# Buffer placement and residual accumulation in the output projection: the `ul` staging pool, tile buffer counts, the scheduler's latency table and `out_pass`

A Trainium2 kernel in Tile, reviewed for correctness before it was run.

## The reference

~~~python
import math
import jax
import jax.numpy as jnp
from jax import lax
import numpy as np
D_MODEL = 2048
BATCH = 1
SEQ = 512
DEPTH = 1
CTX_LEN = 256
GRID_W = 64
D_MIX = D_MODEL
D_GDN = D_MIX // 2
D_RWKV = D_MIX - D_GDN
GDN_HEAD = 128
GDN_HEADS = D_GDN // GDN_HEAD
RWKV_HEAD = 64
RWKV_HEADS = D_RWKV // RWKV_HEAD
CONV_K = 5
CHUNK = 64
LORA_W = 96
LORA_A = 96
EPS = 1e-6
GN_EPS = 64e-5
GDN_COLS = 4 * D_GDN + 4 * GDN_HEADS
RWKV_SHIFT_COLS = 3 * D_RWKV + 2 * LORA_W + 2 * LORA_A
RWKV_COLS = RWKV_SHIFT_COLS + D_RWKV
IN_COLS = GDN_COLS + RWKV_COLS
kernel_name = "hybrid_gdn_rwkv7_prefix_dit_layer"
def rmsnorm(x, g):
    xf = x.astype(jnp.float32)
    y = xf * lax.rsqrt(jnp.mean(xf * xf, axis=-1, keepdims=True) + EPS)
    return (y * g.astype(jnp.float32)).astype(x.dtype)
def l2norm(t):
    return t * lax.rsqrt(jnp.sum(t * t, axis=-1, keepdims=True) + EPS)
def flip_seq(t, d):
    return t if d == 0 else t[:, ::-1]
def centred_dwconv(x, w):
    return lax.conv_general_dilated(
        x, w[:, None, :].astype(x.dtype), window_strides=(1,),
        padding=[(CONV_K // 2, CONV_K // 2)],
        dimension_numbers=('NWC', 'WIO', 'NWC'), feature_group_count=x.shape[-1])
def q_shift_grid(x):
    b, n, ch = x.shape
    rows = n // GRID_W
    q = ch // 4
    p = jnp.pad(x.reshape(b, rows, GRID_W, ch), ((0, 0), (1, 1), (1, 1), (0, 0)))
    left = p[:, 1:-1, :-2, :q]
    right = p[:, 1:-1, 2:, q:2 * q]
    up = p[:, :-2, 1:-1, 2 * q:3 * q]
    down = p[:, 2:, 1:-1, 3 * q:]
    return jnp.concatenate([left, right, up, down], axis=-1).reshape(b, n, ch)
def shift_1d(x):
    h = x.shape[-1] // 2
    p = jnp.pad(x, ((0, 0), (1, 1), (0, 0)))
    return jnp.concatenate([p[:, :-2, :h], p[:, 2:, h:]], axis=-1)
def gated_delta_chunked(q, k, v, beta, g, s0):
    b, n, h, dk = q.shape
    dv = v.shape[-1]
    nc = n // CHUNK
    def chunk(t):
        t = jnp.moveaxis(t, 2, 1)
        return t.reshape((b, h, nc, CHUNK) + t.shape[3:])
    q, k, v, beta, g = (chunk(t) for t in (q, k, v, beta, g))
    g = jnp.cumsum(g, axis=-1)
    idx = jnp.arange(CHUNK)
    tril = idx[:, None] >= idx[None, :]
    strict = idx[:, None] > idx[None, :]
    decay = jnp.exp(jnp.where(tril, g[..., :, None] - g[..., None, :], -jnp.inf))
    kb = k * beta[..., None]
    lmat = jnp.where(strict, jnp.einsum('bhncd,bhnsd->bhncs', kb, k) * decay, 0.0)
    eye = jnp.eye(CHUNK, dtype=jnp.float32)
    tmat = lax.linalg.triangular_solve(eye + lmat, jnp.broadcast_to(eye, lmat.shape),
                                       left_side=True, lower=True, unit_diagonal=True)
    u = tmat @ (v * beta[..., None])
    wk = tmat @ (kb * jnp.exp(g)[..., None])
    attn = jnp.where(tril, jnp.einsum('bhncd,bhnsd->bhncs', q, k) * decay, 0.0)
    g_last = g[..., -1]
    k_tail = k * jnp.exp(g_last[..., None] - g)[..., None]
    q_head = q * jnp.exp(g)[..., None]
    def step(state, inp):
        u_i, wk_i, attn_i, q_i, k_i, gl_i = inp
        v_new = u_i - wk_i @ state
        o_i = q_i @ state + attn_i @ v_new
        state = state * jnp.exp(gl_i)[..., None, None] + jnp.einsum('bhcd,bhce->bhde', k_i, v_new)
        return state, o_i
    xs = tuple(jnp.moveaxis(t, 2, 0) for t in (u, wk, attn, q_head, k_tail, g_last))
    state, o = lax.scan(step, s0, xs)
    o = jnp.moveaxis(o, 0, 2).reshape(b, h, n, dv)
    return jnp.moveaxis(o, 1, 2), state
def gdn_prep(u, conv_w, a_log, dt_bias):
    b, n, _ = u.shape
    qkv = jax.nn.silu(centred_dwconv(u[..., :3 * D_GDN], conv_w)).astype(jnp.float32)
    qkv = qkv.reshape(b, n, 3, GDN_HEADS, GDN_HEAD)
    q = l2norm(qkv[:, :, 0]) * (GDN_HEAD ** -0.5)
    k = l2norm(qkv[:, :, 1])
    v = qkv[:, :, 2]
    z = u[..., 3 * D_GDN:4 * D_GDN]
    gates = u[..., 4 * D_GDN:].astype(jnp.float32).reshape(b, n, 2, 2, GDN_HEADS)
    g = -jnp.exp(a_log) * jax.nn.softplus(gates[:, :, 0] + dt_bias)
    beta = jax.nn.sigmoid(gates[:, :, 1])
    return q, k, v, z, g, beta
def gdn_output(o, z, norm_g):
    b, n = o.shape[:2]
    y = rmsnorm(o, norm_g).reshape(b, n, D_GDN) * jax.nn.silu(z.astype(jnp.float32))
    return y.astype(z.dtype)
def gdn_mixer(u_ctx, u_lat, conv_w, a_log, dt_bias, norm_g):
    streams = (gdn_prep(u_ctx, conv_w, a_log, dt_bias), gdn_prep(u_lat, conv_w, a_log, dt_bias))
    b = u_lat.shape[0]
    outs = [jnp.zeros_like(s[2]) for s in streams]
    for d in range(2):
        state = jnp.zeros((b, GDN_HEADS, GDN_HEAD, GDN_HEAD), jnp.float32)
        for i, (q, k, v, z, g, beta) in enumerate(streams):
            o, state = gated_delta_chunked(flip_seq(q, d), flip_seq(k, d), flip_seq(v, d),
                                           flip_seq(beta[:, :, d], d), flip_seq(g[:, :, d], d), state)
            outs[i] = outs[i] + flip_seq(o, d)
    return (gdn_output(outs[0], streams[0][3], norm_g), gdn_output(outs[1], streams[1][3], norm_g))
def rwkv_heads(t):
    return t.reshape(t.shape[:-1] + (RWKV_HEADS, RWKV_HEAD))
def rwkv_prep(u, shifted, mu, w0, w_up, a0, a_up, k_k, k_a):
    b, n, _ = u.shape
    xs = u[..., :RWKV_SHIFT_COLS]
    xs = (xs + mu * (shifted - xs)).astype(jnp.float32)
    r = xs[..., :D_RWKV]
    k = xs[..., D_RWKV:2 * D_RWKV]
    v = xs[..., 2 * D_RWKV:3 * D_RWKV]
    lo = 3 * D_RWKV
    wd = xs[..., lo:lo + 2 * LORA_W].reshape(b, n, 2, LORA_W)
    ad = xs[..., lo + 2 * LORA_W:].reshape(b, n, 2, LORA_A)
    w_log = -jax.nn.softplus(-(w0 + jnp.einsum('bndr,drc->bndc', jnp.tanh(wd), w_up))) - 0.5
    decay = jnp.exp(-jnp.exp(w_log))
    a = jax.nn.sigmoid(a0 + jnp.einsum('bndr,drc->bndc', ad, a_up))
    kk = l2norm(rwkv_heads(k * k_k))
    k_dir = k[:, :, None] * (1.0 + (a - 1.0) * k_a)
    z = u[..., RWKV_SHIFT_COLS:]
    return rwkv_heads(r), rwkv_heads(v), kk, rwkv_heads(decay), rwkv_heads(a), rwkv_heads(k_dir), z
def rwkv7_scan(r, w, k, v, kk, b_vec, s0):
    def step(state, inp):
        r_t, w_t, k_t, v_t, kk_t, b_t = inp
        sa = -jnp.einsum('bhvk,bhk->bhv', state, kk_t)
        state = (state * w_t[:, :, None, :] + sa[..., None] * b_t[:, :, None, :]
                 + v_t[..., None] * k_t[:, :, None, :])
        return state, jnp.einsum('bhvk,bhk->bhv', state, r_t)
    xs = tuple(jnp.moveaxis(t, 1, 0) for t in (r, w, k, v, kk, b_vec))
    state, o = lax.scan(step, s0, xs)
    return jnp.moveaxis(o, 0, 1), state
def rwkv_output(o, bonus, z, gn_g, gn_b):
    b, n = o.shape[:2]
    mu = jnp.mean(o, axis=-1, keepdims=True)
    var = jnp.mean(jnp.square(o - mu), axis=-1, keepdims=True)
    y = ((o - mu) * lax.rsqrt(var + GN_EPS)).reshape(b, n, D_RWKV) * gn_g + gn_b
    y = (y + bonus.reshape(b, n, D_RWKV)) * jax.nn.silu(z.astype(jnp.float32))
    return y.astype(z.dtype)
def rwkv_mixer(u_ctx, u_lat, mu, w0, w_up, a0, a_up, k_k, k_a, r_k, gn_g, gn_b):
    streams = (
        rwkv_prep(u_ctx, shift_1d(u_ctx[..., :RWKV_SHIFT_COLS]), mu, w0, w_up, a0, a_up, k_k, k_a),
        rwkv_prep(u_lat, q_shift_grid(u_lat[..., :RWKV_SHIFT_COLS]), mu, w0, w_up, a0, a_up, k_k, k_a),
    )
    b = u_lat.shape[0]
    outs = [jnp.zeros_like(s[0]) for s in streams]
    bonus = [jnp.zeros_like(s[0]) for s in streams]
    for d in range(2):
        state = jnp.zeros((b, RWKV_HEADS, RWKV_HEAD, RWKV_HEAD), jnp.float32)
        for i, (r, v, kk, decay, a, k_dir, z) in enumerate(streams):
            k_d = k_dir[:, :, d]
            o, state = rwkv7_scan(flip_seq(r, d), flip_seq(decay[:, :, d], d), flip_seq(k_d, d),
                                  flip_seq(v, d), flip_seq(kk, d), flip_seq(kk * a[:, :, d], d), state)
            outs[i] = outs[i] + flip_seq(o, d)
            bonus[i] = bonus[i] + jnp.sum(r * k_d * r_k, axis=-1, keepdims=True) * v
    return (rwkv_output(outs[0], bonus[0], streams[0][6], gn_g, gn_b),
            rwkv_output(outs[1], bonus[1], streams[1][6], gn_g, gn_b))
def setup_inputs(seed: int = 0) -> dict:
    key = jax.random.key(seed)
    ks = jax.random.split(key, 24)
    f32 = jnp.float32
    def nrm(k, shape, s):
        return s * jax.random.normal(k, shape, f32)
    dt = jnp.exp(jax.random.uniform(ks[9], (DEPTH, 2, GDN_HEADS), f32, math.log(1e-3), math.log(1e-1)))
    return {
        "x": nrm(ks[0], (BATCH, SEQ, D_MODEL), 1.0),
        "c": nrm(ks[1], (BATCH, D_MODEL), 1.0),
        "ctx": nrm(ks[2], (BATCH, CTX_LEN, D_MODEL), 1.0),
        "c_ctx": nrm(ks[3], (D_MODEL,), 1.0),
        "w_ada": nrm(ks[4], (DEPTH, D_MODEL, 3 * D_MODEL), 0.5 * D_MODEL ** -0.5),
        "b_ada": nrm(ks[5], (DEPTH, 3 * D_MODEL), 0.02),
        "norm_g": 1.0 + nrm(ks[6], (DEPTH, D_MODEL), 0.02),
        "w_in": nrm(ks[7], (DEPTH, D_MODEL, IN_COLS), D_MODEL ** -0.5),
        "gdn_conv_w": nrm(ks[8], (DEPTH, CONV_K, 3 * D_GDN), CONV_K ** -0.5),
        "gdn_a_log": jnp.log(jax.random.uniform(ks[10], (DEPTH, 2, GDN_HEADS), f32, 1.0, 16.0)),
        "gdn_dt_bias": dt + jnp.log(-jnp.expm1(-dt)),
        "gdn_norm_g": 1.0 + nrm(ks[11], (DEPTH, GDN_HEAD), 0.02),
        "rwkv_mu": jax.random.uniform(ks[12], (DEPTH, RWKV_SHIFT_COLS), f32),
        "rwkv_w0": jax.random.uniform(ks[13], (DEPTH, 2, D_RWKV), f32, -4.0, 1.0),
        "rwkv_w_up": nrm(ks[14], (DEPTH, 2, LORA_W, D_RWKV), 0.5 * LORA_W ** -0.5),
        "rwkv_a0": nrm(ks[15], (DEPTH, 2, D_RWKV), 0.5),
        "rwkv_a_up": nrm(ks[16], (DEPTH, 2, LORA_A, D_RWKV), 0.5 * LORA_A ** -0.5),
        "rwkv_k_k": 0.85 + nrm(ks[17], (DEPTH, D_RWKV), 0.05),
        "rwkv_k_a": 1.0 + nrm(ks[18], (DEPTH, D_RWKV), 0.05),
        "rwkv_r_k": nrm(ks[19], (DEPTH, RWKV_HEADS, RWKV_HEAD), 0.1),
        "rwkv_gn_g": 1.0 + nrm(ks[20], (DEPTH, D_RWKV), 0.02),
        "rwkv_gn_b": nrm(ks[21], (DEPTH, D_RWKV), 0.02),
        "w_out": nrm(ks[22], (DEPTH, D_MIX, D_MODEL), D_MIX ** -0.5),
        "final_norm_g": 1.0 + nrm(ks[23], (D_MODEL,), 0.02),
    }
def reference(x, c, ctx, c_ctx, w_ada, b_ada, norm_g, w_in, gdn_conv_w, gdn_a_log, gdn_dt_bias,
              gdn_norm_g, rwkv_mu, rwkv_w0, rwkv_w_up, rwkv_a0, rwkv_a_up, rwkv_k_k, rwkv_k_a,
              rwkv_r_k, rwkv_gn_g, rwkv_gn_b, w_out, final_norm_g):
    for layer in range(DEPTH):
        shift, scale, gate = jnp.split(jax.nn.silu(c) @ w_ada[layer] + b_ada[layer], 3, axis=-1)
        shift_c, scale_c, gate_c = jnp.split(jax.nn.silu(c_ctx) @ w_ada[layer] + b_ada[layer], 3, axis=-1)
        h = rmsnorm(x, norm_g[layer]) * (1.0 + scale[:, None]) + shift[:, None]
        hc = rmsnorm(ctx, norm_g[layer]) * (1.0 + scale_c) + shift_c
        u = h @ w_in[layer]
        uc = hc @ w_in[layer]
        ya_c, ya = gdn_mixer(uc[..., :GDN_COLS], u[..., :GDN_COLS], gdn_conv_w[layer],
                             gdn_a_log[layer], gdn_dt_bias[layer], gdn_norm_g[layer])
        yb_c, yb = rwkv_mixer(uc[..., GDN_COLS:], u[..., GDN_COLS:], rwkv_mu[layer], rwkv_w0[layer],
                              rwkv_w_up[layer], rwkv_a0[layer], rwkv_a_up[layer], rwkv_k_k[layer],
                              rwkv_k_a[layer], rwkv_r_k[layer], rwkv_gn_g[layer], rwkv_gn_b[layer])
        if layer + 1 < DEPTH:
            ctx = ctx + gate_c * (jnp.concatenate([ya_c, yb_c], axis=-1) @ w_out[layer])
        x = x + gate[:, None] * (jnp.concatenate([ya, yb], axis=-1) @ w_out[layer])
    return rmsnorm(x, final_norm_g)
_first_inputs = setup_inputs
def setup_inputs(seed=0):
    import zlib
    import numpy as np
    out = dict(_first_inputs(seed))
    spreads = {}
    factors = {'c_ctx': 26.08,
     'b_ada': 3.068,
     'norm_g': 7.446,
     'gdn_norm_g': 64.0,
     'rwkv_w_up': 53.504,
     'rwkv_k_k': 64.0,
     'rwkv_k_a': 5.387,
     'rwkv_gn_g': 64.0,
     'rwkv_gn_b': 64.0,
     'final_norm_g': 8.167,
     'ctx': 8.0,
     'gdn_conv_w': 7.118,
     'gdn_a_log': 8.0,
     'gdn_dt_bias': 8.0,
     'rwkv_w0': 8.0}
    for name, (base, spread) in spreads.items():
        noise = np.random.default_rng([zlib.crc32(name.encode()), seed]).standard_normal(out[name].shape)
        drawn = base * np.exp(spread * noise) if base else spread * noise
        out[name] = jnp.asarray(drawn.astype(out[name].dtype))
    for name, factor in factors.items():
        out[name] = (out[name] * factor).astype(out[name].dtype)
    return out
_narrow_inputs = setup_inputs
def setup_inputs(seed=0):
    out = dict(_narrow_inputs(seed))
    wider = {'gdn_norm_g': 12.0,
     'rwkv_k_k': 12.0,
     'rwkv_gn_g': 12.0,
     'rwkv_gn_b': 12.0,
     'final_norm_g': 3.19}
    for name, times in wider.items():
        mean = out[name].mean()
        out[name] = (mean + times * (out[name] - mean)).astype(out[name].dtype)
    return out
_drawn_inputs = setup_inputs
def setup_inputs(seed=0):
    import zlib
    import numpy as np
    out = dict(_drawn_inputs(seed))
    spreads = {}
    factors = {'rwkv_k_k': 2.792, 'rwkv_gn_g': 2.848, 'rwkv_gn_b': 2.695, 'gdn_norm_g': 2.681}
    for name, (base, spread) in spreads.items():
        noise = np.random.default_rng([zlib.crc32(name.encode()), seed]).standard_normal(out[name].shape)
        drawn = base * np.exp(spread * noise) if base else spread * noise
        out[name] = jnp.asarray(drawn.astype(out[name].dtype))
    for name, factor in factors.items():
        out[name] = (out[name] * factor).astype(out[name].dtype)
    return out
~~~

## The kernel before

This version passed the check below.

Parts that the change does not touch are left out, as marked.

~~~python
import heapq
import numpy as np
import concourse.bass as bass
import concourse.tile as tile
from concourse import mybir
F32 = mybir.dt.float32
F32R = mybir.dt.float32r
BF16 = mybir.dt.bfloat16
AF = mybir.ActivationFunctionType
ALU = mybir.AluOpType
PSUM = bass.MemoryType.PSUM
DRAM = bass.MemoryType.DRAM
P = 128
DM = 2048
KT = DM // P
SEQ = 512
CTX = 256
NSLOT = 8
EPS = 1e-6
GN_EPS = 64e-5
CDEC = 0.6065306597126334
HEADS = 8
SB = 48
KA = 12
CST = {}
# ... lines 26 to 31 left out
NCST = _off
NCST_KEEP, NCST_M = CST["mz0"][0], CST["ones"][0]
PAR = {}
# ... lines 35 to 40 left out
NPAR = _off
NPAR_F = PAR["bgt"][0]
def constants():
# ... lines 44 to 50 left out
    s, t = r % 64, np.arange(64)[None, :]
    put("ident", np.eye(P))
    put("bd", same)
    put("mz0", np.concatenate([t > s, t >= s, t > s], 1))
# ... lines 55 to 70 left out
KV = ["Gk", "Gv", "Rk", "Rv"]
JOBS = ["Gq", "Gk", "Gv", "Gz", "Rr", "Rk", "Rv", "Rz"]
def layout(inp):
    def rows(a, w=P):
        return np.asarray(a).reshape(-1, w).T
    f = {k: np.asarray(v) for k, v in inp.items()}
    xt = np.concatenate([f["x"][0], f["ctx"][0]], 0).T.reshape(KT, P, SEQ + CTX).transpose(1, 0, 2)
    wa = f["w_ada"][0].reshape(2, 8, P, 3, KT, P)
    wada = np.concatenate([wa[:, :, :, 1::-1].transpose(4, 0, 2, 1, 3, 5).reshape(32, P, KT * P),
# ... lines 80 to 116 left out
    arrays = {
        "xt": xt, "wada": wada, "wl": wl.reshape(4, P, 4 * 416),
        "win": win.reshape(64, P, KT * P), "wout": wout,
        "wup": wup.reshape(NSLOT, 96, 512), "par": par, "adt": adt, "cst": constants(),
    }
    return {k: np.ascontiguousarray(v) for k, v in arrays.items()}
H64 = (slice(0, 64), slice(64, 128))
SHAPES = {"xt": (P, KT, 768), "wada": (48, P, 2048), "wl": (4, P, 1664), "win": (64, P, 2048),
          "wout": (4 * KT, P, 512), "wup": (NSLOT, 96, 512), "par": (P, NPAR), "adt": (1, 32), "cst": (P, NCST)}
LAT = {"VV": 127, "VA": 128, "VG": 155, "VT": 149, "VS": 110, "AV": 142, "AA": 140, "AG": 125, "AT": 164, "AS": 110,
       "GG": 97, "GV": 60, "GA": 75, "GT": 120, "GS": 110, "TV": 196, "TA": 197, "TG": 224, "TS": 200,
       "ST": 2000, "SV": 600, "SA": 600, "SG": 600}
OWN = {"V": 120, "A": 148, "G": 107}
EXTRA = {"V": 93, "A": 70, "G": 48, "T": 50, "S": 50, "P": 0}
HAM, WARM = 10240 / 3, 3060
class View:
    def __init__(self, tile, ap, path):
        self.t, self.g, self.path = tile, ap, path
    shape = property(lambda s: s.g.shape)
    dtype = property(lambda s: s.t.dtype)
    def __getitem__(self, k):
        return View(self.t, self.g[k], self.path + ((0, k),))
# ... lines 139 to 145 left out
    def real(self):
        x, sh = self.t.slot.ap, self.t.shape
        assert x is not None, (self.t.pool.name, self.t.key, self.t.order)
        if self.t.pool.space != DRAM:
            x = x[0:sh[0], 0:int(np.prod(sh[1:]))]
# ... lines 151 to 199 left out
class VPool:
# ... lines 201 to 203 left out
    def tile(self, shape, dtype=F32, tag=None, bufs=1, name=None):
# ... lines 205 to 207 left out
        bufs = self.rec.cfg.get("bufs", {}).get(f"{self.name}.{key}", bufs)
        if key not in self.tags:
            self.tags[key] = [bufs, [], 0, 0, shape, dtype, name]
        e = self.tags[key]
# ... lines 212 to 219 left out
        return View(t, self.rec.proto(shape), ())
    def release(self):
        self.rec.pool_op("close", self)
class Op:
    __slots__ = ("eng", "fn", "args", "kw", "npred", "succ", "ready", "dur", "tiles", "need", "prio", "idx", "src",
                 "end", "ps", "bytes", "key", "hold", "rows", "passes", "sync", "pos", "load", "fill", "bun", "cells", "cls", "lock")
    def clone(self):
        o = Op()
# ... lines 228 to 232 left out
class Rec:
# ... lines 234 to 242 left out
    def proto(self, shape):
        shape = tuple(shape)
        if shape not in self.protos:
            self.protos[shape] = self.scratch.dram_tensor(f"p{len(self.protos)}", shape, F32, kind="ExternalInput").ap()
# ... lines 247 to 615 left out
    def emit(self, order):
        for s, o in order:
            if o.eng == "P":
# ... lines 619 to 625 left out
                p.real = self.tc.alloc_tile_pool(name=p.name, bufs=1, **kw)
                for k, t in p.tags.items():
                    for q, sl in enumerate(t[1]):
                        sl.ap = p.real.tile(list(t[4]), t[5], name=f"{t[6]}_{q}")
# ... lines 630 to 645 left out
class Mix:
    LANE = {"VO": 0, "Ktok": 0, "bonus": 0, "Z": 1, "KQ": 1, "KR": 1, "SV": 1, "Dd": 1}
# ... lines 648 to 659 left out
    def tl(self, shape, tag, bufs=1, dt=F32):
        pool = self.k.lane[self.ln][self.LANE[tag]] if self.ph and tag in self.LANE else self.mp
        return pool.tile(shape, dt, tag=tag, bufs=bufs, name=self.k.nm(tag))
# ... lines 663 to 673 left out
    def prep_g(self):
        k, i, ph, nj, nch, n, wk, SH = self.k, self.i, self.ph, self.nj, self.nch, self.n, self.wk, self.SH
        S = k.S
        Z = self.zt()
# ... lines 678 to 741 left out
    def prep_r(self):
        k, i, ph, nj, nch, n, wk = self.k, self.i, self.ph, self.nj, self.nch, self.n, self.wk
        V, G, S, mp, dv, cs = k.V, k.G, k.S, self.mp, k.dvo, k.cs
        wup = mp.tile([96, 2, 2, P], F32, tag="wup", bufs=1, name=k.nm("wup"))
# ... lines 746 to 779 left out
    def lora(self, q):
# ... lines 781 to 783 left out
        t = self.mp.tile([96, SEQ], F32, tag="lora", bufs=1, name=k.nm("lr"))
# ... lines 785 to 880 left out
    def send(self):
        k, i, ph, nj, S = self.k, self.i, self.ph, self.nj, self.k.S
        DA, DD = self.DD = [k.dp.tile([w, 4, 2, 3 * nj, 32, 32], F32, tag=f"{t}{ph}", bufs=2, name=k.nm(t))
                            for t, w in (("DA", 1), ("DD", 2))]
        DA = DA[0]
# ... lines 886 to 888 left out
    def solve(self):
        k, i, ph, nb = self.k, self.i, self.ph, self.nb
        V, G, S = k.V, k.G, k.S
# ... lines 892 to 907 left out
    def levels(self):
        k, i, ph, nj, Z = self.k, self.i, self.ph, self.nj, self.Z
        V, S = k.V, k.S
        DN, DL = self.DD[1][0], self.DD[1][1]
        RT = self.t2("lt")[:, 0:96 * nj].rearrange("p (u t) -> p u t", t=32)
# ... lines 913 to 917 left out
        FC = (slice(32, 64), slice(0, 32))
# ... lines 919 to 945 left out
    def chain(self):
        k, i, ph, nj, nch, ln, Z = self.k, self.i, self.ph, self.nj, self.nch, self.ln, self.Z
        V, A, G, S = k.V, k.A, k.G, k.S
        KR, KQ, SV, Ktok = self.KR, self.KQ, self.SV, self.Ktok
        D2 = range(2)
        if ph:
            og, orr = (k.po.tile([P, 4, 128], F32, tag="po", bufs=2, name=k.nm(t)) for t in ("og", "or"))
# ... lines 953 to 958 left out
        if ph:
            SG = self.tl([P, 2, P], "SG", 2)
# ... lines 961 to 963 left out
        for st in range(nch):
# ... lines 965 to 1004 left out
            if ph:
                R = [self.tl([P, 128], f"R{d}") if st < 4 else self.VO[:, cc[d]] for d in D2]
                for d in D2:
                    k.stt(R[d], pch[:, ksr[d]], k.SGN[:, cc[d], 8 * d + i:8 * d + i + 1], self.VO[:, cc[d]], ALU.mult, ALU.add)
            else:
                R = [self.tl([P, 128], "R0")] * 2
# ... lines 1011 to 1052 left out
            if not last:
# ... lines 1054 to 1066 left out
                SG = sgn
            if ph:
                for d in D2:
# ... lines 1070 to 1080 left out
                    else:
                        G.tensor_tensor(o, o, x, ALU.subtract)
        if not ph:
            S.dma_start(k.SG_d[i], SG)
            for h in range(2):
# ... lines 1086 to 1131 left out
ORDERS = (("prep_g", "prep_r", "prep_d 0", "blocks 0", "prep_d 1", "blocks 1"),
# ... lines 1133 to 1137 left out
class Kernel:
# ... lines 1139 to 1146 left out
    def nm(self, s):
        self.uid += 1
        return f"{s}_{self.uid}"
    def act(self, out, in_, func, bias=0.0, scale=1.0, accum=None):
        kw = {} if accum is None else {"accum_out": accum}
        self.A.activation(out, in_, func, bias=bias, scale=scale, **kw)
    def pl(self, b):
        return self.G if self.cfg.get("pl", 0) >> b & 1 and self.rec.lookidx else None
    def stt(self, out, in0, scalar, in1, op0, op1):
        self.V.scalar_tensor_tensor(out, in0, scalar, in1, op0, op1)
    def tt(self, out, a, b, op, eng=None):
        (eng or self.V).tensor_tensor(out, a, b, op)
    def mm(self, out, lhsT, rhs, start=True, stop=True, shared=False):
        kw = {"skip_group_check": True} if shared else {}
        self.T.matmul(out, lhsT, rhs, start=start, stop=stop, **kw)
    def cs(self, n):
        o, w = CST[n]
        return self.cst[:, o:o + w] if o < NCST_KEEP else self.cstm[:, o - NCST_KEEP:o - NCST_KEEP + w]
# ... lines 1165 to 1174 left out
        with self.tc.manual_schedule():
            self.rec.emit(order)
    def pool(self, name, **kw):
        return self.rec.pool(name, **kw)
    def setup(self):
        S, V, A, G = self.S, self.V, self.A, self.G
        self.cp = self.pool("cp")
        self.mc = self.pool("mpC", side="right")
        self.hl = self.pool("hl", side="right")
        self.hc = self.pool("hc", side="right")
        self.dp = self.pool("dp", space=DRAM)
        cp = self.cp
        self.cst = cp.tile([P, NCST_KEEP], F32, name="cst")
        self.cstm = cp.tile([P, NCST_M - NCST_KEEP], BF16, name="cstm")
        self.par = cp.tile([P, NPAR - NPAR_F], F32, name="par")
        self.parf = self.hc.tile([P, NPAR_F], F32, name="parf")
        S.dma_start(self.parf, self.I["par"][:, 0:NPAR_F])
        S.dma_start(self.par, self.I["par"][:, NPAR_F:NPAR])
        S.dma_start(self.cst, self.I["cst"][:, 0:NCST_KEEP])
        a = [self.hl.tile([P, KA, SEQ], F32R, name=n) for n in ("hhi", "hlo")]
        b = self.y_tiles()
        self.hx = [(a[0][:, k], a[1][:, k]) if k < KA else (b[0][:, k - KA], b[1][:, k - KA]) for k in range(KT)]
        self.mhalf = cp.tile([P, 1], F32, name="mhalf")
        G.memset(self.mhalf, -0.5)
        self.ones1 = cp.tile([P, 1], F32, name="ones1")
        G.memset(self.ones1, 1.0)
        zero = cp.tile([P, 1], BF16, name="zero16")
        G.memset(zero, 0.0)
        self.zero16 = bc(zero, [P, 128])
        dv = cp.tile([P, 160], F32, name="dv")
# ... lines 1205 to 1219 left out
        self.scT = self.hc.tile([P, KT, 32], F32, name="scT")
        G.memset(self.scT, 0.0)
        th = self.hc.tile([P, 32], F32, name="cth")
        o0 = PAR["c"][0]
        cv = self.parf[:, o0:o0 + 32]
        self.act(th, cv, AF.Tanh, scale=0.5)
        self.stt(self.scT[:, :, 0:2].rearrange("p k m -> p m k"), th.rearrange("p (m k) -> p m k", m=2), 1.0,
                 cv.rearrange("p (m k) -> p m k", m=2), ALU.add, ALU.mult)
        self.gs = self.hc.tile([P, KT, 4], F32, name="gs")
        def t16(n, k=16):
            return {ph: (self.hc, cp)[ph].tile([P, (2, 4)[ph], k], F32, name=f"{n}{ph}") for ph in (0, 1)}
        self.Gc, self.negEG, self.beta = t16("Gc"), t16("negEG"), t16("beta")
        self.BS, self.BT = ({ph: (self.hc, cp)[ph].tile([P, (4, 8)[ph], 8], F32, name=f"{n}{ph}") for ph in (0, 1)} for n in ("BS", "BT"))
        self.EGS = {ph: (self.hc, cp)[ph].tile([P, (4, 8)[ph], 2, 8], F32, name=f"EGS{ph}") for ph in (0, 1)}
        self.SGN = cp.tile([P, 8, 16], F32, name="SGN")
        self.grow_d = [self.dp.tile([16, 2, (2, 4)[ph], 64], F32, name=f"growd{ph}") for ph in (0, 1)]
        self.SG_d = self.dp.tile([NSLOT, P, 2, P], F32, name="SGd")
        self.SR_d = self.dp.tile([NSLOT, P, 2, 64], F32, name="SRd")
        self.lora_d = self.dp.tile([4, 96, SEQ], F32, name="lorad")
        self.u_d = self.dp.tile([8, NSLOT, P, SEQ], F32, name="ud")
        self.y_d = self.dp.tile([KT, P, SEQ], F32, name="yd")
        self.rt_d = self.dp.tile([P, KT, SEQ], F32, name="rtd")
    def front(self):
        S, V, A, G = self.S, self.V, self.A, self.G
        self.chi = self.hc.tile([P, KT, CTX], F32R, name="chi")
        self.clo = self.hc.tile([P, KT, CTX], F32R, name="clo")
        self.pg = self.pool("pg", space=PSUM)
        wm = self.pmt("wm", "g")[:, 384:512]
        self.mm(wm, self.zero16, self.zero16)
        self.mm(wm, self.zero16, self.zero16, False, False, True)
        self.rec.warm = self.rec.ops[-1]
        self.pm, self.po, self.pp = (self.pool(n, space=PSUM) for n in ("pm", "po", "pp"))
        fq = self.pool("fq", side="right")
        fp = self.pool("fp")
        fc = {n: fp.tile([P, CST[n][1]], F32, name="f" + n) for n in ("ones", "sel")}
        for n, t in fc.items():
            S.dma_start(t, self.I["cst"][:, CST[n][0]:CST[n][0] + CST[n][1]])
        fcs = fc.get
        xt = fp.tile([P, KT, 768], F32, name="xt")
        for kt in range(KT):
            S.dma_start(xt[:, kt], self.I["xt"][:, kt])
        wa = {}
        def load_wa(j):
            if j < 32:
                wa[j] = fp.tile([P, 8, 256], F32, tag="wa", bufs=3, name=self.nm("wa"))
                S.dma_start(wa[j], self.I["wada"][j].rearrange("p (k m) -> p k m", m=256))
        wl = {}
        def load_wl(kt):
            if kt < KT:
                wl[kt] = fq.tile([P, 416], F32, tag="wl", bufs=2, name=self.nm("wl"))
# ... lines 1270 to 1275 left out
        rs = fp.tile([P, 768], F32, name="rs")
        for kt in range(KT):
            sq = rs if kt == 0 else fp.tile([P, 768], F32, tag="tmp", bufs=2, name=self.nm("sq"))
            self.act(sq, xt[:, kt], AF.Square)
            if kt:
                self.tt(rs, rs, sq, ALU.add)
# ... lines 1282 to 1285 left out
        rst = fp.tile([P, 6], F32, name="rst")
        V.tensor_scalar(rst, pss[:, 0:6], 1.0 / DM, EPS, ALU.mult, ALU.add)
        G.tensor_tensor(rst, rst, bc(self.mhalf, [P, 6]), ALU.pow)
        self.bcast_rows(rs, rst, 6, fcs("ones"), fp, lambda n: self.pmt("br"))
        accl = [p.tile([P, 512], F32, tag=t, bufs=2, name=f"accl{k}") for k, (p, t) in
                enumerate(((self.pp, "pp"), (self.pp, "pp"), (self.pm, "pm"), (self.pm, "pm")))]
        accc = [self.po.tile([P, 512], F32, tag="po", bufs=2, name=f"accc{k}") for k in range(2)]
        for k in range(2):
            mz = (96, 128)[k]
            self.mm(accc[k][0:mz], z16[:, 0:mz], bc(z16[:, 0:1], [P, 512]), True, False)
        for kt in range(KT):
            self.rec.shift = -self.cfg.get("fsh", 200)
            ps = self.pmt("ada", "g")[:, 0:256]
            for jj in range(2):
                j = 2 * kt + jj
                w = wa.pop(j)
                with self.rec.bundle():
                    for k in range(8):
                        g = k % 4
                        self.mm(ps[32 * g:32 * g + 32], self.scT[:, 8 * jj + k, :], w[:, k, :],
                                jj == 0 and k < 4, jj == 1 and k >= 4)
                load_wa(j + 3)
            load_wl(kt + 2)
            ar = fp.tile([P, 256], F32, tag="ar", bufs=2, name=self.nm("ar"))
            V.tensor_copy(ar, ps)
            p2 = self.pmt("sel", "r")[:, 0:4]
            self.mm(p2[:, 0:2], ar[:, 0:128], fcs("sel"))
            self.mm(p2[:, 2:4], ar[:, 128:256], fcs("sel"))
            gs = self.gs[:, kt]
            V.tensor_scalar(gs[:, 0:2], p2[:, 0:2], self.dvo["b1"][:, kt:kt + 1], self.pc("ng", kt), ALU.add, ALU.mult)
            V.tensor_scalar(gs[:, 2:4], p2[:, 2:4], self.pc("bsh", kt), None, ALU.add)
            self.tt(xt[:, kt], xt[:, kt], rs, ALU.mult)
            t = fp.tile([P, 768], F32, tag="tmp", bufs=2, name=self.nm("ht"))
            self.act(t[:, 0:512], xt[:, kt, 0:512], AF.Identity, bias=gs[:, 2:3], scale=gs[:, 0:1])
            self.act(t[:, 512:768], xt[:, kt, 512:768], AF.Identity, bias=gs[:, 3:4], scale=gs[:, 1:2])
            for hi, lo, v in ((*self.hx[kt], t[:, 0:512]),
                              (self.chi[:, kt], self.clo[:, kt], t[:, 512:768])):
                self.act(hi, v, AF.Copy)
                self.tt(lo, v, hi.bitcast(F32), ALU.subtract)
            self.rec.shift = 0
            wraw = wl.pop(kt)
            whi = fq.tile([P, 416], F32R, tag="wlh", bufs=2, name=self.nm("wlh"))
            self.act(whi, wraw, AF.Copy)
            wlo = fq.tile([P, 416], F32R, tag="wll", bufs=2, name=self.nm("wll"))
            self.tt(wlo, wraw, whi.bitcast(F32), ALU.subtract)
            for k in range(4):
                m = 128 if k == 3 else 96
                c0 = 96 * k
                n = 0
                xh, xl = self.hx[kt]
                for wt, hl, hc in ((whi, xh, self.chi), (whi, xl, self.clo), (wlo, xh, self.chi)):
                    st = wt[:, c0:c0 + m]
                    self.mm(accl[k][0:m, :], st, hl, kt == 0 and n == 0, kt == KT - 1 and n == 2)
                    self.mm(accc[k // 2][0:m, 256 * (k % 2):256 * (k % 2) + 256], st, hc[:, kt], False,
                            kt == KT - 1 and n == 2 and k % 2 == 1)
                    n += 1
        fp.release()
        fq.release()
        lp = self.lp = self.pool("lp")
        self.solNL = lp.tile([96, 2, 32, 32], F32, name="solNL")
        self.solT = lp.tile([96, 256], F32, name="solT")
        self.Sbd = lp.tile([P, 2, 2, P], F32, name="Sbd")
        G.memset(self.Sbd, 0.0)
        self.wp = self.pool("wp")
        self.ul = self.pool("ul")
        self.upA = self.pool("upA")
        fp = self.pool("fp2")
        self.lora = {ph: [(self.hc, fp)[ph].tile([96, (CTX, SEQ)[ph]], F32, name=f"lora{ph}{k}") for k in range(4)] for ph in (0, 1)}
        fc = fp.tile([P, NCST - NCST_KEEP], F32, name="fc2")
        self.rec.shift = self.cfg.get("eshift", 150)
        S.dma_start(fc, self.I["cst"][:, NCST_KEEP:NCST])
        V.tensor_copy(self.cstm, fc[:, 0:NCST_M - NCST_KEEP])
        def fcs(n):
            o, w = CST[n]
            return fc[:, o - NCST_KEEP:o - NCST_KEEP + w]
        e = self.cfg.get("eshift", 150)
        for k in range(4):
            mu, om = self.pc("mul", k)[0:96], self.dvo["oml"][0:96, k:k + 1]
            for ph in (1, 0):
# ... lines 1365 to 1367 left out
                n, o = (512, 64) if ph else (256, 1)
                self.act(dst, src, AF.Identity, scale=om)
                self.stt(dst[:, 0:n - o], src[:, o:n], mu, dst[:, 0:n - o], ALU.mult, ALU.add)
                self.rec.shift = e
# ... lines 1372 to 1375 left out
        graw = fp.tile([P, 768], F32, name="graw")
        self.act(graw[96:128, 0:512], accl[3][96:128, :], AF.Copy)
        self.act(graw[96:128, 512:768], accc[1][96:128, 256:512], AF.Copy)
        self.gates(fp, fcs, graw)
        self.rec.shift = 0
        fp.release()
    def gates(self, fp, fcs, graw):
        S, V, A, G = self.S, self.V, self.A, self.G
        adt = fp.tile([P, 32], F32, name="adt")
        S.dma_start(adt, bc(self.I["adt"], [P, 32]))
        ea = fp.tile([P, 16], F32, name="ea")
        self.act(ea, adt[:, 0:16], AF.Exp)
        for ph in (0, 1):
# ... lines 1389 to 1391 left out
            for j in range(nj):
                self.T.transpose(pg[:, j], graw[96:128, c0 + 128 * j:c0 + 128 * j + 128], self.cs("ident")[96:128, 96:128])
            w = [fp.tile([P, nj, 16], F32, tag=f"gw{k}", name=self.nm("gw")) for k in range(6)]
            x, y, z, z2, ac, gg = w
            sh = [P, nj, 16]
            self.tt(x, pg[:, :, 0:16], bc(adt[:, 16:32].unsqueeze(1), sh), ALU.add)
            self.act(y, x, AF.Abs)
            self.act(y, y, AF.Exp, scale=-1.0)
            V.tensor_scalar_add(z, y, 2.0)
            V.reciprocal(z, z)
# ... lines 1402 to 1421 left out
            pq = self.pv("pq", "g", P, nj, 16)
            self.mm(pq, self.cs("bd"), gg)
            tl = fp.tile([P, nj, 16], F32, tag="tail", name=self.nm("tail"))
            self.tt(tl, pq, self.Gc[ph], ALU.subtract)
# ... lines 1426 to 1439 left out
            gr = fp.tile([16, nj, 128], F32, tag="gr", name=self.nm("gr"))
            pr = self.pv("pr", "r", 16, nj, 128)
            for j in range(nj):
                self.T.transpose(pr[:, j], self.Gc[ph][:, j], self.cs("ident"))
            V.tensor_copy(gr, pr)
            for p in range(2):
                S.dma_start(self.grow_d[ph][:, p], gr[:, :, 64 * p:64 * p + 64])
            V.tensor_scalar_mul(ne, ne, -1.0)
            if ph:
                for p in range(2):
                    V.tensor_copy(self.SGN[H64[p], p::2], ne[H64[p]])
    def bcast_rows(self, dst, col, nj, ones, pool, psum):
        for g in range(0, nj, 4):
            m = min(4, nj - g)
            ps = psum(g // 4)
            for j in range(m):
                dg = pool.tile([P, P], F32, tag="dg", bufs=2, name=self.nm("dg"))
                self.V.tensor_scalar_mul(dg, self.cs("ident"), col[:, g + j:g + j + 1])
                self.mm(ps[:, 128 * j:128 * j + 128], ones, dg)
            self.act(dst[:, 128 * g:128 * (g + m)], ps[:, 0:128 * m], AF.Copy)
    def w_raw(self, src):
        raw = self.wp.tile([P, 4, P], F32, tag="raw", bufs=3, name=self.nm("wr"))[:, 0:src.shape[1]]
        self.S.dma_start(raw, src)
        return raw
    def split(self, src, eng=None):
        raw = self.w_raw(src)
        hi = self.wp.tile([P, 4, P], F32R, tag="hi", bufs=3, name=self.nm("wh"))[:, 0:src.shape[1]]
        lo = self.wp.tile([P, 4, P], F32R, tag="lo", bufs=3, name=self.nm("wl"))[:, 0:src.shape[1]]
        self.act(hi, raw, AF.Copy)
        self.tt(lo, raw, hi.bitcast(F32), ALU.subtract, eng)
        return hi, lo
    def proj(self, kind, i, ctx, lat, part=None):
        dst = []
        if lat:
            dst.append((self.pp.tile([P, 512], F32, tag="pp", bufs=2, name=self.nm("pp")), self.hx, SEQ))
        if ctx:
            dst.append((self.po.tile([P, 512], F32, tag="po", bufs=2, name=self.nm("pc")),
                        [(self.chi[:, k], self.clo[:, k]) for k in range(KT)], CTX))
        src = self.I["win"][JOBS.index(kind) * NSLOT + i].rearrange("p (k m) -> p k m", m=P)
        k0, k1 = {None: (0, KT), 0: (0, KA), 1: (KA, KT)}[part]
        cut = [k0] + [k for k in range(4, KT, 4) if k0 < k < k1] + [k1]
        for a, b in zip(cut, cut[1:]):
            hi, lo = self.split(src[:, a:b])
            for kt in range(a, b):
                for d, hx, n in dst:
                    xh, xl = hx[kt]
                    for m, (w, x) in enumerate(((hi, xh), (hi, xl), (lo, xh))):
                        self.mm(d[:, 0:n], w[:, kt - a], x, kt == k0 and m == 0, kt == k1 - 1 and m == 2)
        u_d = self.u_d[JOBS.index(kind), i]
        if ctx:
            self.evac((kind, i, 0), dst[-1][0])
        if lat:
            t = self.ul.tile([P, SEQ], F32, tag="ul", bufs=2, name=self.nm(kind))
            if part == 0:
                self.act(t, dst[0][0], AF.Copy)
            else:
                if part == 1:
                    self.S.dma_start(t, u_d)
                    self.tt(dst[0][0], dst[0][0], t, ALU.add)
                self.evac((kind, i, 1), dst[0][0], t)
            self.S.dma_start(u_d, t)
    def gate(self, i):
        G = self.G
        acc = None
        for h in range(4):
            raw = self.upA.tile([P, 4, P], F32, tag="gw", bufs=3, name=self.nm("gw"))
# ... lines 1506 to 1508 left out
                self.tt(raw, raw, acc, ALU.add, G)
            acc = raw
        self.tt(acc[:, 0:2], acc[:, 0:2], acc[:, 2:4], ALU.add, G)
        self.tt(acc[:, 0], acc[:, 0], acc[:, 1], ALU.add, G)
        p2 = self.pmt("gp")
        self.mm(p2[:, 0:1], acc[:, 0], self.ones1)
        self.V.tensor_scalar(self.dvo["gt"][:, i:i + 1], p2[:, 0:1], 0.5, self.pc("bgt", i), ALU.mult, ALU.add)
    def u_load(self, kind, i):
        tag = "uz" if kind[1] == "z" else "u"
        t = self.u[(kind, i, 1)] = self.mp.tile([P, SEQ], F32, tag=tag, bufs=(3, 1)[tag == "uz"], name=self.nm(kind))
        self.S.dma_start(t, self.u_d[JOBS.index(kind), i])
    def shift_kinds(self, tidx, ph):
        bounds = ((864, "L"), (1728, "R"), (2592, "U"), (3456, "D")) if ph else ((1728, "b"), (3456, "f"))
        res, p = [], 0
        while p < P:
            ch = tidx * P + p
            end, kind = next(b for b in bounds if ch < b[0])
            q = min(P, end - tidx * P)
            while p < q:
# ... lines 1528 to 1540 left out
    def evac(self, job, ps, t=None):
        V = self.V
        kind, i, ph = job
        n = SEQ if ph else CTX
        if not ph:
            t = self.u[(kind, i, 0)] = self.upA.tile([P, n], F32, tag="u", bufs=6, name=self.nm(kind))
        o = t[:, 0:n]
        if kind[1] == "z":
            self.act(o, ps[:, 0:n], AF.Tanh, scale=0.5)
            self.stt(o, o, 1.0, ps[:, 0:n], ALU.add, ALU.mult)
        elif kind[0] == "G":
            ct = {"Gq": 0, "Gk": 8, "Gv": 16}[kind] + i
            self.act(o, ps[:, 0:n], AF.Identity, scale=self.pc("conv", 48 + ct))
            for tap in (0, 1, 3, 4):
                s = tap - 2
                lo, hi = max(0, -s), n - max(0, s)
                self.stt(t[:, lo:hi], ps[:, lo + s:hi + s], self.pc("conv", 24 * tap + ct), t[:, lo:hi],
                         ALU.mult, ALU.add)
            self.act(ps[:, 0:n], o, AF.Tanh, scale=0.5)
            self.stt(o, ps[:, 0:n], 1.0, o, ALU.add, ALU.mult)
        else:
            ct = {"Rr": 0, "Rk": 8, "Rv": 16}[kind] + i
            self.act(o, ps[:, 0:n], AF.Identity, scale=self.dvo["om"][:, ct:ct + 1])
            for p0, p1, kd in self.shift_kinds(ct, ph):
                d = self.shift_ap(o[p0:p1], kd, False)
                s = self.shift_ap(ps[p0:p1, 0:n], kd, True)
                self.stt(d, s, self.pc("mu", ct)[p0:p1], d, ALU.mult, ALU.add)
    def rsq(self, dst, src, add, mul=1.0):
# ... lines 1569 to 1573 left out
    def pmt(self, n="pm", tag="pm"):
        if tag == "pm":
            return self.pm.tile([P, 512], F32, tag=tag, bufs=2, name=self.nm(n))
        return self.pg.tile([P, 512], F32, tag=tag, name=self.nm(n))
    def pv(self, n, tag, p, nj, m):
        return self.pmt(n, tag)[0:p, 0:nj * m].rearrange("p (j m) -> p j m", j=nj)
    def transposes(self, src, nj, tag="pm"):
        ps = self.pmt("tr", tag)
        v = ps.rearrange("p (j m) -> p j m", m=P)
        for j in range(nj):
            self.T.transpose(v[:, j], src[:, 128 * j:128 * j + 128], self.cs("ident"))
        return v[:, 0:nj]
    def mixer(self, i, ph, ln):
# ... lines 1587 to 1597 left out
    def main(self):
        self.u = {}
        self.tbufs = {"t": (4, 5), "lt": (1, 1), "ot": (0, 2), "dg": (1, 1)}
        self.mp = self.pool("mpA")
        defer = self.cfg.get("defer", [])
        for i in range(NSLOT):
            for k in KV:
                self.proj(k, i, True, [k, i] not in defer)
            for k in range(2):
                self.gate(2 * i + k)
            self.mixer(i, 0, 0)
        self.hc.release()
        self.mp.release()
        self.upA.release()
        self.mp = self.pool("mpB")
        self.lane = [[self.pool(f"lane0{c}") for c in "ab"], None]
        todo = [(k, i) for i in range(NSLOT) for k in ("Gk", "Rk", "Rr", "Gv", "Gq", "Rv", "Gz", "Rz")
                if k not in KV or [k, i] in defer]
        n0, n1 = self.cfg.get("n0", 3), self.cfg.get("n1", 8)
        rest = []
        def jobs(l, late, part):
            self.rec.shift = self.cfg.get("jsh", 3000) * late
            self.rec.fill = self.cfg.get("jfill", 9000) * late
            for j in l:
                self.proj(*j, False, True, None if part == 0 and j[1] < n1 else part)
            self.rec.shift = self.rec.fill = 0
        for i in range(NSLOT):
            if i < n0:
                jobs([j for j in todo if j[1] == i], 0, 0)
                if i == n0 - 1:
                    rest = [j for j in todo if j[1] > i]
                    jobs(rest, 1, 0)
            if i == n0:
                self.hl.release()
                self.xp = self.pool("xp", side="right")
                self.lane[1] = [self.pool(f"lane1{c}", side="right") for c in "ab"]
                rest = [j for j in rest if j[1] >= n1]
            if i >= n0:
                jobs([j for j in rest if j[1] == i], 0, 1)
                if i == n0:
                    jobs([j for j in rest if j[1] > i], 1, 1)
                    rest = []
            for k in (("Rk", "Gk") if self.cfg.get("rg", 1) else ("Gk", "Rk")) + ("Rr", "Gv", "Gq", "Rv", "Gz", "Rz"):
                self.u_load(k, i)
            ln = 0 if i < n0 else 1 - (i - n0) % 2
            if i == 7:
                self.lane[1 - ln][1].release()
                self.lane[1 - ln][0].release()
                self.fin = self.pool("fin", **({} if ln else {"side": "right"}))
                self.rt = self.fin.tile([P, KT, SEQ], F32, name="rt")
                self.sqa = [self.fin.tile([P, SEQ], F32, name=f"sqa{v}") for v in range(2)]
# ... lines 1649 to 1652 left out
        self.out_last()
        self.fw.release()
        self.lane[ln][0].release()
    def passes(self, i):
        for p in self.cfg.get("passes", {"3": [0], "5": [1], "7": [2]}).get(str(i), []):
# ... lines 1658 to 1661 left out
    def y_tiles(self):
        return [self.mc.tile([P, 4, SEQ], F32R, tag=t, bufs=1, name=self.nm(t)) for t in ("yh", "yl")]
# ... lines 1664 to 1669 left out
    def y_split(self, q, y, eng=None):
        self.act(self.yh[:, q], y, AF.Copy)
        self.tt(self.yl[:, q], y, self.yh[:, q].bitcast(F32), ALU.subtract, eng)
    def out_pass(self, p):
# ... lines 1674 to 1678 left out
        for i in range(KT):
            ps = self.pp.tile([P, 512], F32, tag="pp", bufs=2, name=self.nm("pp"))
            if p < 3:
                hi, lo = self.split(self.I["wout"][16 * p + i].rearrange("p (k m) -> p k m", m=P), eng)
                o = 0
            else:
                o = 2 * (i % 2)
                if o == 0:
                    hi, lo = self.split(self.I["wout"][24 + 8 * p + i // 2].rearrange("p (k m) -> p k m", m=P), eng)
            for k in range(n):
                for m, (w, hx) in enumerate(((hi, yh), (hi, yl), (lo, yh))):
                    self.mm(ps, w[:, o + k], hx[:, k], k == 0 and m == 0, k == n - 1 and m == 2)
            g = self.dvo["gt"][:, i:i + 1]
            if p == 3:
                r = self.rt[:, i]
                self.S.dma_start(r, self.rt_d[:, i])
                self.stt(r, ps, g, r, ALU.mult, ALU.add)
                continue
            x, r = (self.xp.tile([P, SEQ], F32, tag=t, bufs=2, name=self.nm(t)) for t in ("xr", "xt"))
            self.S.dma_start(x, self.rt_d[:, i] if p else self.I["xt"][:, i, 0:SEQ])
            self.act(r, ps, AF.Copy, scale=g)
            self.tt(r, r, x, ALU.add, self.G)
            self.S.dma_start(self.rt_d[:, i], r)
    def last_w(self, ln):
        self.lane[ln][1].release()
        self.fw = self.pool("fw", **({"side": "right"} if ln else {}))
        self.wl = []
        for j in range(8):
            hi, lo = (self.fw.tile([P, 4, P], F32R, name=f"{n}{j}") for n in ("fh", "fl"))
            raw = self.w_raw(self.I["wout"][56 + j].rearrange("p (k m) -> p k m", m=P))
            self.act(hi, raw, AF.Copy)
            self.tt(lo, raw, hi.bitcast(F32), ALU.subtract, self.G if self.cfg.get("flo", 1) else None)
            self.wl.append((hi, lo))
    def out_last(self):
        ones = self.fin.tile([P, P], F32, name="onesf")
# ... lines 1714 to 1716 left out
        for hf in range(2):
            t = slice(256 * hf, 256 * hf + 256)
            for i in range(KT):
                hi, lo = self.wl[i // 2]
                o = 2 * (i % 2)
                ps = (self.pp.tile([P, 512], F32, tag="pp", bufs=2, name=self.nm("pp")) if i % 2 == 0 else self.pmt("po"))[:, 0:256]
                for k in range(2):
                    for m, (w, hx) in enumerate(((hi, yh), (hi, yl), (lo, yh))):
                        self.mm(ps, w[:, o + k], hx[:, k, t], k == 0 and m == 0, k == 1 and m == 2)
                r = self.rt[:, i, t]
                self.stt(r, ps, self.dvo["gt"][:, i:i + 1], r, ALU.mult, ALU.add)
                v = i % 3 == 2 or i == KT - 1
                acc = self.sqa[v][:, t]
                new = i in (0, 2)
                sq = acc if new else self.fin.tile([P, 256], F32, tag="sqf", bufs=4, name=self.nm("sqf"))
                self.act(sq, r, AF.Square)
                if not new:
                    self.tt(acc, acc, sq, ALU.add, None if v else self.G)
            self.final(hf, ones)
            self.rec.shift = 0
    def final(self, hf, ones):
        t = slice(256 * hf, 256 * hf + 256)
        for i in range(0, KT, 2):
            for q in range(i, i + 2):
                r = self.rt[:, q, t]
                self.act(r, r, AF.Copy, scale=self.pc("fng", q))
        ps = self.pmt("fs", "g")
        for j in range(2):
            for v in range(2):
                self.mm(ps[:, j:j + 1], self.sqa[v][:, 256 * hf + 128 * j:256 * hf + 128 * j + 128], ones[:, 0:1], v == 0, v == 1)
        col = self.fin.tile([P, 2], F32, name=f"fcol{hf}")
        self.V.tensor_scalar(col, ps[:, 0:2], 1.0 / DM, EPS, ALU.mult, ALU.add)
        self.G.tensor_tensor(col, col, bc(self.mhalf, [P, 2]), ALU.pow)
        rs = self.fin.tile([P, 256], F32, name=f"rsf{hf}")
        self.bcast_rows(rs, col, 2, ones, self.fin, lambda n: self.pmt("br", "r"))
        self.rec.shift = self.cfg.get("fshift", 300) * (hf == 0)
        for i in range(0, KT, 2):
            r = self.rt[:, i:i + 2, t]
            self.tt(r, r, bc(rs.unsqueeze(1), [P, 2, 256]), ALU.mult, self.G if i // 2 in self.cfg.get("fg", ((1, 4, 6), (2, 5)))[hf] else None)
            self.S.dma_start(self.out[:, i:i + 2, t], r)
    def close(self):
        self.fin.release()
        self.xp.release()
        self.mc.release()
        self.mp.release()
        self.ul.release()
        self.wp.release()
        self.pp.release()
        self.po.release()
        self.pm.release()
        self.pg.release()
        self.lp.release()
        self.cp.release()
        self.dp.release()
def build(tc, I, out, cfg=None):
    Kernel(tc, I, out, cfg).build()
def kernel(**inputs):
    import concourse.bacc as bacc
    from concourse.bass_utils import run_bass_kernel_spmd
    arrays = layout(inputs)
    nc = bacc.Bacc("TRN2", target_bir_lowering=False, num_devices=1)
    I = {n: nc.dram_tensor(n, arrays[n].shape, F32, kind="ExternalInput").ap() for n in SHAPES}
    out = nc.dram_tensor("out", (P, KT, SEQ), F32, kind="ExternalOutput").ap()
# ... lines 1780 to 1782 left out
    o = r.results[0]["out"]
    return np.ascontiguousarray(o.transpose(2, 1, 0).reshape(1, SEQ, DM))
~~~

## The change

The `ul` staging pool moves to the right-hand stack beside `hl`, so its 4 KiB are freed with `hl`. That room pays for five `u` buffers instead of three, so the mixer's inputs can be prefetched further ahead. The output passes keep the unscaled running sum in `rt_d` and feed it back into PSUM with an identity matmul, so the gate and the residual `x` are applied once, in pass 3, and the GpSimd add disappears. The scheduler also gets a cost of 1500 for dependent DMAs on the sync queue.

~~~diff
--- before.py
+++ after.py
@@ -125,9 +125,9 @@
           "wout": (4 * KT, P, 512), "wup": (NSLOT, 96, 512), "par": (P, NPAR), "adt": (1, 32), "cst": (P, NCST)}
 LAT = {"VV": 127, "VA": 128, "VG": 155, "VT": 149, "VS": 110, "AV": 142, "AA": 140, "AG": 125, "AT": 164, "AS": 110,
        "GG": 97, "GV": 60, "GA": 75, "GT": 120, "GS": 110, "TV": 196, "TA": 197, "TG": 224, "TS": 200,
        "ST": 2000, "SV": 600, "SA": 600, "SG": 600}
-OWN = {"V": 120, "A": 148, "G": 107}
+OWN = {"V": 120, "A": 148, "G": 107, "S": 1500}
 EXTRA = {"V": 93, "A": 70, "G": 48, "T": 50, "S": 50, "P": 0}
 HAM, WARM = 10240 / 3, 3060
 class View:
     def __init__(self, tile, ap, path):
@@ -1180,8 +1180,9 @@
         S, V, A, G = self.S, self.V, self.A, self.G
         self.cp = self.pool("cp")
         self.mc = self.pool("mpC", side="right")
         self.hl = self.pool("hl", side="right")
+        self.ul = self.pool("ul", side="right")
         self.hc = self.pool("hc", side="right")
         self.dp = self.pool("dp", space=DRAM)
         cp = self.cp
         self.cst = cp.tile([P, NCST_KEEP], F32, name="cst")
@@ -1305,9 +1306,9 @@
                         self.mm(ps[32 * g:32 * g + 32], self.scT[:, 8 * jj + k, :], w[:, k, :],
                                 jj == 0 and k < 4, jj == 1 and k >= 4)
                 load_wa(j + 3)
             load_wl(kt + 2)
-            ar = fp.tile([P, 256], F32, tag="ar", bufs=2, name=self.nm("ar"))
+            ar = fp.tile([P, 256], F32, tag="ar", bufs=1, name=self.nm("ar"))
             V.tensor_copy(ar, ps)
             p2 = self.pmt("sel", "r")[:, 0:4]
             self.mm(p2[:, 0:2], ar[:, 0:128], fcs("sel"))
             self.mm(p2[:, 2:4], ar[:, 128:256], fcs("sel"))
@@ -1346,9 +1347,8 @@
         self.solT = lp.tile([96, 256], F32, name="solT")
         self.Sbd = lp.tile([P, 2, 2, P], F32, name="Sbd")
         G.memset(self.Sbd, 0.0)
         self.wp = self.pool("wp")
-        self.ul = self.pool("ul")
         self.upA = self.pool("upA")
         fp = self.pool("fp2")
         self.lora = {ph: [(self.hc, fp)[ph].tile([96, (CTX, SEQ)[ph]], F32, name=f"lora{ph}{k}") for k in range(4)] for ph in (0, 1)}
         fc = fp.tile([P, NCST - NCST_KEEP], F32, name="fc2")
@@ -1452,9 +1452,9 @@
         for g in range(0, nj, 4):
             m = min(4, nj - g)
             ps = psum(g // 4)
             for j in range(m):
-                dg = pool.tile([P, P], F32, tag="dg", bufs=2, name=self.nm("dg"))
+                dg = pool.tile([P, P], F32, tag="dg", bufs=1 + (pool.name == "fin"), name=self.nm("dg"))
                 self.V.tensor_scalar_mul(dg, self.cs("ident"), col[:, g + j:g + j + 1])
                 self.mm(ps[:, 128 * j:128 * j + 128], ones, dg)
             self.act(dst[:, 128 * g:128 * (g + m)], ps[:, 0:128 * m], AF.Copy)
     def w_raw(self, src):
@@ -1488,9 +1488,10 @@
         u_d = self.u_d[JOBS.index(kind), i]
         if ctx:
             self.evac((kind, i, 0), dst[-1][0])
         if lat:
-            t = self.ul.tile([P, SEQ], F32, tag="ul", bufs=2, name=self.nm(kind))
+            pool, tag = (self.xp, "xr") if part == 1 else (self.ul, "ul")
+            t = pool.tile([P, SEQ], F32, tag=tag, bufs=2, name=self.nm(kind))
             if part == 0:
                 self.act(t, dst[0][0], AF.Copy)
             else:
                 if part == 1:
@@ -1514,9 +1515,9 @@
         self.mm(p2[:, 0:1], acc[:, 0], self.ones1)
         self.V.tensor_scalar(self.dvo["gt"][:, i:i + 1], p2[:, 0:1], 0.5, self.pc("bgt", i), ALU.mult, ALU.add)
     def u_load(self, kind, i):
         tag = "uz" if kind[1] == "z" else "u"
-        t = self.u[(kind, i, 1)] = self.mp.tile([P, SEQ], F32, tag=tag, bufs=(3, 1)[tag == "uz"], name=self.nm(kind))
+        t = self.u[(kind, i, 1)] = self.mp.tile([P, SEQ], F32, tag=tag, bufs=(5, 1)[tag == "uz"], name=self.nm(kind))
         self.S.dma_start(t, self.u_d[JOBS.index(kind), i])
     def shift_kinds(self, tidx, ph):
         bounds = ((864, "L"), (1728, "R"), (2592, "U"), (3456, "D")) if ph else ((1728, "b"), (3456, "f"))
         res, p = [], 0
@@ -1627,8 +1628,9 @@
                 if i == n0 - 1:
                     rest = [j for j in todo if j[1] > i]
                     jobs(rest, 1, 0)
             if i == n0:
+                self.ul.release()
                 self.hl.release()
                 self.xp = self.pool("xp", side="right")
                 self.lane[1] = [self.pool(f"lane1{c}", side="right") for c in "ab"]
                 rest = [j for j in rest if j[1] >= n1]
@@ -1684,21 +1686,23 @@
             else:
                 o = 2 * (i % 2)
                 if o == 0:
                     hi, lo = self.split(self.I["wout"][24 + 8 * p + i // 2].rearrange("p (k m) -> p k m", m=P), eng)
+            if p:
+                x = self.xp.tile([P, SEQ], F32, tag="xr", bufs=2, name=self.nm("xr"))
+                self.S.dma_start(x, self.rt_d[:, i])
+                self.mm(ps, self.cs("ident"), x, True, False)
             for k in range(n):
                 for m, (w, hx) in enumerate(((hi, yh), (hi, yl), (lo, yh))):
-                    self.mm(ps, w[:, o + k], hx[:, k], k == 0 and m == 0, k == n - 1 and m == 2)
+                    self.mm(ps, w[:, o + k], hx[:, k], not p and k == 0 and m == 0, k == n - 1 and m == 2)
             g = self.dvo["gt"][:, i:i + 1]
             if p == 3:
                 r = self.rt[:, i]
-                self.S.dma_start(r, self.rt_d[:, i])
+                self.S.dma_start(r, self.I["xt"][:, i, 0:SEQ])
                 self.stt(r, ps, g, r, ALU.mult, ALU.add)
                 continue
-            x, r = (self.xp.tile([P, SEQ], F32, tag=t, bufs=2, name=self.nm(t)) for t in ("xr", "xt"))
-            self.S.dma_start(x, self.rt_d[:, i] if p else self.I["xt"][:, i, 0:SEQ])
-            self.act(r, ps, AF.Copy, scale=g)
-            self.tt(r, r, x, ALU.add, self.G)
+            r = self.xp.tile([P, SEQ], F32, tag="xt", bufs=2, name=self.nm("xt"))
+            self.act(r, ps, AF.Copy)
             self.S.dma_start(self.rt_d[:, i], r)
     def last_w(self, ln):
         self.lane[ln][1].release()
         self.fw = self.pool("fw", **({"side": "right"} if ln else {}))
@@ -1758,9 +1762,8 @@
         self.fin.release()
         self.xp.release()
         self.mc.release()
         self.mp.release()
-        self.ul.release()
         self.wp.release()
         self.pp.release()
         self.po.release()
         self.pm.release()
~~~

## The check

The check is the build for the chip, then a run in the instruction-level simulator with its race detector on. The run must end, and the outputs must be finite and agree with the reference within bounds. The ways it can end:

A. it passes
B. a data race: two accesses to the same memory (SBUF, PSUM or DRAM) that nothing orders, a PSUM bank conflict among them
C. a semaphore race: a wait that different increments can meet, or an increment or clear that is not ordered with a wait and can change what the wait sees
D. deadlock or hang: instructions wait on each other for ever, whether the build finds the cycle, the simulator stops, or the run times out
E. NaN or inf turns up in an output or on the way
F. wrong values: finite, but they differ from the reference by more than the check allows
G. a read of memory that was never written or still holds another tile's data, or an access out of bounds
H. the build refuses the kernel: no space, an operand or instruction that the hardware rules do not allow, or a check of the builder such as low-precision accumulation
I. the chip stops the program with an error

## The review, before the run

**SBUF space (least trust).** The front phase now holds `ul` together with `fp` and `fq`.
- Right side: `mc` 16 KiB, `hl` 48, `ul` 2 × 2 = 4, `hc` about 39.6 (`chi` and `clo` 32, `lora0` 4, `scT` 2, small tiles), `fq` 6 × 1664 B = 9.75. That is about 117.4 KiB.
- Left side: `cp` about 7.25 KiB. `fp` is about 83 KiB: `xt` 48, `wa` 24, `rs` 3, `tmp` 6, `ar` 1, `dg` 0.5, `ones` 0.5.
- The total is about 207 KiB. The Trainium skill, "SBUF — State Buffer", gives about 208 KiB usable.
- The net increase is 4 − 1 (`ar`) − 0.5 (`dg`) = 2.5 KiB. The two cuts look sized for this, but the left-out constant and parameter widths leave about 1 KiB of doubt.

**Later phases.**
- Phase 0 (`mpA`) only moves `ul` across sides, so its sum is unchanged.
- After `i == n0`, freeing `ul` (−4) balances `u` at five buffers (+4). The same holds for `fin` and `fw`.
- Trips `i < n0` grow by 4 KiB. They hold `hl` plus `ul` (52 KiB) where later trips hold `xp` plus `lane1` (8 KiB plus a lane). They fit whenever a lane is at least 44 KiB. `fin` (about 43.6 KiB) replaces a lane, so that size is plausible.

**Stack order.** The right stack is mc, hl, ul, hc, fq. Releases run fq, hc, `self.ul.release()`, `self.hl.release()`, then xp and lane1 open. The left stack loses `ul` between `wp` and `upA`, and `close()` drops its release. Both sides stay last-in, first-out.

**Use of `ul` after release.** With the default `n1 = 8`, every job recorded before `i == n0` gets part `None` and uses `ul`. From `i == n0` on, `rest` is empty. With a smaller `n1` those jobs have `part == 1` and take `xp`'s `xr` tile, and `xp` is open by then. Stores out of `ul` are accesses that the pool close must wait for, just as `hl`'s close waits for its matmul reads.

**Single buffers.** `dg` is written by VectorE, read by one matmul, then rewritten. `ar` is written once and read by two `sel` matmuls per `kt`. Neither needs two live tiles, so this costs time and creates no cycle. `1 + (pool.name == "fin")` is valid because `VPool.tile` already uses `self.name`.

**`out_pass` arithmetic.** Pass 0 stores `ps` unscaled. Passes 1 and 2 start with `self.mm(ps, self.cs("ident"), x, True, False)` and store the sum. Pass 3 adds the stored sum the same way, loads `I["xt"][:, i, 0:SEQ]` into `rt`, and computes `ps * g + r`. `out_last` adds the last two blocks times `g`. The result is x + gate · (full sum), each term once.

**PSUM group.** The start flag is `not p and k == 0 and m == 0`: in pass 0 the first weight matmul starts, otherwise only the identity matmul does. The output is 512 fp32, one whole bank, which the Trainium skill, "PSUM — Partial Sum Buffer", allows. So all bits of the bank are set before the accumulating matmuls. Mixing dtypes in a group has a precedent: `accc` starts with the zero operand `z16` and continues with F32R. Both identity operands are F32. F32 accumulation is already used in the `ada` and final-norm sums.

**Ordering of `rt_d`, `xr`, `xt`.** Load `rt_d[:, i]`, identity matmul, remaining matmuls, ACT copy, store `rt_d[:, i]`: a data chain through tracked tiles. `xp` lives until `close()`, so pass 3 may use it. The `rt` load no longer reads `rt_d`, and the input it reads is never written.

**Slots and hangs.** An early identity matmul can hold one of two `pp` slots while `y` is unfinished. `y` depends only on earlier code, whose `pp` tiles were claimed earlier, so no cycle forms. Six `u` tiles pass through five slots in order.

**Scheduler.** `OWN["S"]` sits in a latency table. Its use is left out, but it should alter order and not dependencies.

**Numerics.** Identity times a finite x adds only zeros. `x` is fully loaded before it is read. Scaling by `g` once changes only rounding.

A 83%, B 2%, C 1%, D 2%, E 1%, F 2%, G 1%, H 7%, I 1%.

Forecast: A.

## The result

The version passed the check. It also gave the right result on a Trainium2 chip.

## Which parts matter

Each of these was run through the same check:

- the change without its part at lines 1492 to 1518 (from `t = self.ul.tile([P, SEQ], F32, tag="ul", bufs=2, name=self.nm(kind))`) of the kernel before: deadlocked ("DeadlockException: Deadlock detected! /   line 1782, in kernel: with tile.TileContext(nc) as tc:")
- the change without its part at lines 1694 to 1762 (from `self.S.dma_start(r, self.rt_d[:, i])`) of the kernel before: was refused by the build ("AssertionError: Pool already released /   line 1787, in kernel: build(tc, I, out) /   line 1778, in build: Kernel(tc, I, out, cfg).build()")

## Why

The version builds, runs clean and agrees with the reference, on the chip too. Three places carried the risk.

**The life of `ul`.** The pool now opens between `hl` and `hc` on the right side and closes at `i == n0` with `self.ul.release()`, just before `self.hl.release()`. This keeps last-in, first-out order there. Two edits must go with the earlier close, and each lies in a part that was left out in a run.

- `close()` must no longer release the pool. With lines 1694 to 1762 left as before, its old `self.ul.release()` stands after the one at `i == n0`. The build refused with "AssertionError: Pool already released". That part also holds arithmetic edits, which this run never reached.
- A projection recorded after the close must not stage through `ul`. The new line is `pool, tag = (self.xp, "xr") if part == 1 else (self.ul, "ul")`. With lines 1492 to 1518 left as before, the build found a deadlock on leaving the `TileContext`.

In code order, `self.ul.release()` comes first, then the opening of `xp` and `lane1`, then the calls `jobs(..., 0, 1)` and `jobs(..., 1, 1)`. If such late jobs exist, a likely cycle has `xp` or `lane1` wait for the old bytes of `ul`, while an access recorded later still needs `ul` and is queued behind that waiter. The message names no tile.

The removed part also returns `u` from five buffers to three, so the run does not separate the two edits. Three buffers passed in the kernel before. But with the default `n1 = 8` no `part == 1` job exists after the close. The first reading therefore needs a configuration with a smaller `n1`, and lines that would show it are left out.

**The running sum.** Passes 1 to 3 load `rt_d` into `xr` and issue `self.mm(ps, self.cs("ident"), x, True, False)`. The weight matmuls then start only under `not p and k == 0 and m == 0`. A second start would clear the bank's written-bits, and the first weight matmul would overwrite the loaded sum with no error from the chip (not run).

The drain became `self.act(r, ps, AF.Copy)`. Keeping `scale=g` there would apply the gate again in every later pass (not run). Pass 3 loads `I["xt"]` and applies `g` once. Loading `rt_d` there instead would add the old sum a second time, ungated, and lose `x` (not run). The output check supports the whole chain. The order load, matmul, copy, store runs through tiles and `rt_d`, and the race detector found nothing.

**Space.** `ul` now coexists with `fp` and `fq`. Cutting `ar` to one buffer saves 1 KiB, and cutting `dg` to one outside `fin` saves 0.5 KiB, against 4 KiB more. The build accepted the result. The margin is not printed, so whether the front needed both cuts is not settled.

Nothing shown tests `OWN["S"]`, the cut of `ar` and `dg`, or the five `u` buffers alone.

## On a chip

The result states that the version gave the right values on a Trainium2 chip, so the identity matmul that carries the sum and the mixed-dtype PSUM group are confirmed there as well as in the simulator. Nothing shown gives a chip timing, so whether the new schedule is faster stays open.

## The review in hindsight

The forecast was right. Three steps decided it: the byte count of the front phase (about 207 KiB against about 208), the check of release order on both stacks, and the sum followed through all passes, with the single start flag in passes 1 to 3.

Two steps match the ablations. The review noted that `close()` "drops its release", and a run shows the build refuses the kernel with that part left as before. It also worked out that with a smaller `n1` the late jobs "take `xp`'s `xr` tile, and `xp` is open by then".

One weighting may have been weak. The review led with "With the default `n1 = 8`" and treated the other case as a side branch, although the configuration in use is in left-out lines. If the deadlock came from the staging line rather than from the three `u` buffers, the side branch is the one that runs. The conclusion held because both branches were closed.

The space estimate left about 1 KiB of doubt. It was marked as the point of least trust, and H was given 7%, which is fair for constants that cannot be read.

## What to carry to other kernels

When a pool is closed earlier than before, find every later use of it and every later release: an old second release was refused by the build here, and a run that restored the old staging line, together with fewer `u` buffers, deadlocked. When a stored sum is fed back through a matmul, check that the first matmul of the group carries the start flag and that no later matmul into the same bank and 32-partition quadrants does until the group ends. The Trainium skill, "PSUM — Partial Sum Buffer", says that a wrong clear of the written-bits gives wrong numbers and no error. Follow any scale factor through every pass and count that it is applied once.
